# A change to a kernel

A Trainium2 kernel in raw Bass. Each change is traced through the code before it is run; then its result is given, and at the end why.

## The inputs

From the reference program:

~~~python
D_MODEL = 1024
BATCH = 1
SEQ = 1024
DEPTH = 1
DEC_BATCH = 1
DEC_SEQ = 32
PAST_LEN = 256
CHUNK = 64
MEM_LEN = 256
HG_HEADS = 4
HG_DIM = 128
HG_WIDTH = HG_HEADS * HG_DIM
FX_HEADS = 8
FX_DIM = 64
FX_WIDTH = FX_HEADS * FX_DIM
MIX_WIDTH = HG_WIDTH + FX_WIDTH
IN_COLS = 4 * HG_WIDTH + 3 * FX_WIDTH + FX_HEADS
Q_BLOCK = 128
XA_HEADS = 4
XA_DIM = D_MODEL // XA_HEADS
N_GROUPS = 4
EXPERTS_PER_GROUP = 8
N_EXPERTS = N_GROUPS * EXPERTS_PER_GROUP
TOP_K = 2
D_EXPERT = 512
ROW_BLOCK = 128
LN_EPS = 1e-5
RMS_EPS = 1e-6
DN_ALPHA = (2 * DEPTH) ** 0.25
DN_BETA = (8 * DEPTH) ** -0.25
kernel_name = 'hymba_style_hgrn2_fox_hmoe_stream_step'
F32 = jnp.float32
~~~

The reference program's inputs, by name, type and shape:

~~~text
x_prompt: float32 [1, 1024, 1024]
x_sample: float32 [1, 32, 1024]
cache_fox_k: float32 [1, 1, 256, 8, 64]
cache_fox_v: float32 [1, 1, 256, 8, 64]
cache_fox_logf: float32 [1, 1, 256, 8]
state_hgrn: float32 [1, 1, 4, 128, 128]
cache_mem_k: float32 [1, 1, 256, 4, 256]
cache_mem_v: float32 [1, 1, 256, 4, 256]
mem_prompt: float32 [1, 256, 1024]
w_in: float32 [1, 1024, 3592]
fox_fbias: float32 [1, 8]
hgrn_lb: float32 [2, 512]
hgrn_norm_g: float32 [1, 512]
w_out: float32 [1, 1024, 1024]
ln1_g: float32 [1, 1024]
ln1_b: float32 [1, 1024]
xa_wq: float32 [1, 1024, 1024]
xa_wk: float32 [1, 1024, 1024]
xa_wv: float32 [1, 1024, 1024]
xa_wo: float32 [1, 1024, 1024]
ln2_g: float32 [1, 1024]
ln2_b: float32 [1, 1024]
moe_w_group: float32 [1, 1024, 4]
moe_b_group: float32 [1, 4]
moe_w_expert: float32 [1, 1024, 32]
moe_b_expert: float32 [1, 32]
moe_w_gate: float32 [1, 32, 1024, 512]
moe_w_up: float32 [1, 32, 1024, 512]
moe_w_down: float32 [1, 32, 512, 1024]
ln3_g: float32 [1, 1024]
ln3_b: float32 [1, 1024]
~~~

## The kernel

This version passes the check below. Parts that the changes do not touch are left out, as marked.

~~~python
import numpy as np
import concourse.bass as bass
from concourse import mybir
from contextlib import ExitStack
F32 = mybir.dt.float32
I32 = mybir.dt.int32
U32 = mybir.dt.uint32
ALU = mybir.AluOpType
ACT = mybir.ActivationFunctionType
AX = mybir.AxisListType
P = 128
D = 1024
KD = D // P
SEQ, DEC = 1024, 32
T = SEQ + DEC
NT = (T + P - 1) // P
PAST, MEM = 256, 256
HH, HD = 4, 128
FH, FD = 8, 64
# ... lines 20 to 22 left out
DE = 512
KE = DE // P
# ... lines 25 to 27 left out
NB = NE + NOVER
ALPHA = 2.0 ** 0.25
LN_EPS, RMS_EPS = 1e-5, 1e-6
BANK = 512
# ... lines 32 to 35 left out
THIRD = T // 3
TQ = T // 4
C_HG, C_FX = HH * HD, FH * FD
def rows_of(t):
    return P if t < NT - 1 else DEC
def cols_of(t):
    return slice(t * P, t * P + rows_of(t))
def build(nc, io):
    ctx = ExitStack()
    with ctx:
        def sem(name):
            return ctx.enter_context(nc.semaphore(name))
# ... lines 48 to 56 left out
        ones = const(P)
        causal_add = const(P)
        keep_le = const(P)
        before = const(P)
# ... lines 61 to 68 left out
        lb = const(HH)
        lb1 = const(HH)
        gain = const(HH)
        nmax = const(4)
        rsum = const(4 * FH).rearrange("p (a h) -> p a h", h=FH)
        rinv = const(2 * FH).rearrange("p (a h) -> p a h", h=FH)
        ebend = const(HH * NT).rearrange("p (h c) -> p h c", c=NT)
# ... lines 76 to 91 left out
        eps_rms = const(1)
# ... lines 93 to 95 left out
        XT, W, MIX = 0, KD * T, KD * T + 8192
        R = MIX + KD * T
        def at(a, n):
            assert a + n <= ARENA, (a, n)
            return arena[:, a:a + n]
        def view(_at, names, **n):
            size = 1
            for v in n.values():
                size *= v
            return at(_at, size).rearrange(f"p ({names}) -> p {names}", **n)
        xT = view(XT, "k t", k=KD, t=T)
        wslot = [view(W + 4096 * s, "k n", k=KD, n=512) for s in range(2)]
        wrows = view(W, "k n", k=KD, n=D)
        mixT = view(MIX, "k t", k=KD, t=T)
        x_in = view(R, "t n", t=NT, n=D)
        qa = view(R, "h t", h=FH, t=T)
        fv = view(R + 8448, "t n", t=NT, n=C_FX)
# ... lines 113 to 118 left out
        fk = view(MIX, "t n", t=NT, n=C_FX)
# ... lines 120 to 122 left out
        small = MIX + 4608 + 3 * T
        lfc = at(small, PAST)
        dc = at(small + PAST, PAST)
# ... lines 126 to 140 stand in the diff
        mkT = view(R + 13312, "g j m", g=2, j=8, m=MEM)
        mvv = view(R + 17408, "g t n", g=2, t=2, n=D)
        x_res = view(R + 21504, "a n", a=2, n=D)
# ... lines 144 to 199 left out
        scrap = at(R + 9216, D)
        TAIL = [NT - 1] + list(range(NT - 1))
        psum = ctx.enter_context(nc.psum_tensor("psum", [P, 8 * BANK], F32))
# ... lines 203 to 209 stand in the diff
        cache_loaded = sem("cache_loaded")
        consts_ready = sem("consts_ready")
        pool_chain, dve_chain, act_chain = sem("pool_chain"), sem("dve_chain"), sem("act_chain")
# ... lines 213 to 220 left out
        f_ready, f_logged, b_ready = (sem(n) for n in ("f_ready", "f_logged", "b_ready"))
        k_ready = sem("k_ready")
        g_exped = sem("g_exped")
        arg_in_ready, arg_mid_ready, arg_end_ready = (sem(n) for n in ("arg_in_ready", "arg_mid_ready", "arg_end_ready"))
        arg_in_taken, exp_done = sem("arg_in_taken"), sem("exp_done")
        hA_dve, hA_pool = sem("hA_dve"), sem("hA_pool")
        state_in = [sem(f"state_in{i}") for i in range(2)]
        state_out = [sem(f"state_out{i}") for i in range(2)]
# ... lines 229 to 234 stand in the diff
        mem_rows_loaded, mem_loaded, mem_out = sem("mem_rows_loaded"), sem("mem_loaded"), sem("mem_out")
        xmax_ready, xexp_ready, xp_ready = sem("xmax_ready"), sem("xexp_ready"), sem("xp_ready")
# ... lines 237 to 251 left out
        fin_ready, mean_ready, centered = sem("fin_ready"), sem("mean_ready"), sem("centered")
        def banked(ps):
# ... lines 254 to 260 stand in the diff
                if b in bank_last:
                    _, _, c, n = jobs[bank_last[b]]
                    need[c] = max(need.get(c, 0), n + 1)
            for c, n in need.items():
                pe.wait_ge(evac[c], n)
            if consumer is not None:
                enter_job(key, banks, consumer)
            return psum[:, banks[0] * BANK:(banks[-1] + 1) * BANK]
        def enter_job(key, banks, consumer):
            assert key not in jobs
            jobs[key] = (len(jobs) + 1, banks, consumer, taken[consumer])
            taken[consumer] += 1
            for b in banks:
                bank_last[b] = key
        def filled(eng, key):
            n, banks, _, _ = jobs[key]
            eng.wait_ge(pe_done, n)
            return psum[:, banks[0] * BANK:(banks[-1] + 1) * BANK]
        def wait_count(eng, s, n):
            if not (isinstance(n, int) and n == 0):
                eng.wait_ge(s, n)
# ... lines 282 to 288 stand in the diff
            used[c] += 1
            ins.then_inc(evac[c], 1)
        def chain_of(eng, s):
            n = [0]
            def link(ins):
                n[0] += 1
                ins.then_inc(s, 1)
                eng.wait_ge(s, n[0])
# ... lines 297 to 299 left out
        off = {n: i * 512 for i, n in enumerate(("zq", "zf", "zi", "zg", "fq", "fk", "fv", "ff"))}
        def halves(w):
            v = w.rearrange("(k p) n -> p k n", p=P)
# ... lines 303 to 312 stand in the diff
            return W_ORDER.index(name) % 2
        def weights(eng, name):
            n = W_ORDER.index(name)
            eng.wait_ge(w_loaded[n % 2], 16 * (n // 2 + 1))
            return wslot[n % 2]
# ... lines 318 to 320 left out
        FOX_FIRST = [0, 5 * FH]
        FV_LATE = [1, NT - 1, 2, 3, 4, 5, 6, 7]
# ... lines 323 to 325 left out
        def key_blocks(i, h):
            if i < NT - 1:
                return [(ka[0:KX, h, j * P:(j + 1) * P], fv[:, j, h * FD:(h + 1) * FD], P) for j in range(i + 1)]
            return [(kac[0:KX, h, j * P:(j + 1) * P], fvc[:, j, h * FD:(h + 1) * FD], P) for j in range(2)] + \
                [(ka[0:KX, h, SEQ:T], fv[0:DEC, NT - 1, h * FD:(h + 1) * FD], DEC)]
# ... lines 331 to 336 stand in the diff
        def _(pe):
            mm = nc.tensor.matmul
# ... lines 339 to 341 left out
            def columns(key, banks, consumer, lhs, rhs):
                ps = free_banks(pe, key, banks, consumer)
                for k in range(KD):
                    for c in range(3):
                        last = mm(ps[:, c * BANK:c * BANK + THIRD], lhs(k), rhs[:, k, c * THIRD:(c + 1) * THIRD],
                                  start=(k == 0), stop=(k == KD - 1))
                last.then_inc(pe_done, 1)
            def rows(key, banks, consumer, lhs, rhs, n, width=512):
                ps = free_banks(pe, key, banks, consumer)
                q = width // 4
                for k in range(KD):
                    if n == DEC:
                        for j in range(4):
                            last = mm(ps[DEC * j:DEC * j + DEC, 0:q], lhs(k), rhs(k)[:, q * j:q * j + q],
                                      start=(k == 0), stop=(k == KD - 1))
                        continue
                    for c in range(width // 512):
                        last = mm(ps[0:n, c * 512:(c + 1) * 512], lhs(k), rhs(k)[:, c * 512:(c + 1) * 512],
                                  start=(k == 0), stop=(k == KD - 1))
                last.then_inc(pe_done, 1)
# ... lines 362 to 415 left out
            ring = [0]
            def values_quarter(t, quarter):
                key, n = ("FV", t), rows_of(t)
                bank = 3 if t != FV_LATE[-1] else 7
# ... lines 420 to 432 left out
            for p, (tiles, nbuf, banks, lag) in enumerate(FOX):
                steps = [(i, h) for i in tiles for h in range(FH)]
                for s in range(len(steps) + lag + 3):
# ... lines 436 to 465 left out
                    if 0 <= u < len(steps):
# ... lines 467 to 474 left out
                        bank = 6 + (FOX_FIRST[p] + u) // FH % 2
# ... lines 476 to 484 left out
                    if u >= 0 and u % FH == 0:
                        i, k = tiles[u // FH], FOX_FIRST[p] // FH + u // FH
                        pe.wait_ge(fo_ready, k + 1)
                        ps = free_banks(pe, ("OT", i), [4 + ring[0] % 2], "act")
                        ring[0] += 1
# ... lines 490 to 513 stand in the diff
                    o = c * P
# ... lines 515 to 535 stand in the diff
                    h, c = HG[s - 2]
# ... lines 537 to 543 stand in the diff
                        pe.wait_ge(state_in[h % 2], 16 * (h // 2 + 1))
                    elif c > 0:
                        emptied(pe, ("DS", s - 3))
# ... lines 547 to 555 stand in the diff
                    a = src[0:n, k:D:KD] if strided else src[0:n, k * P:(k + 1) * P]
                    last = turn(ps[:, k * P:k * P + n], a)
# ... lines 558 to 580 left out
            pe.wait_ge(hg_ready, HH)
# ... lines 582 to 616 left out
            ring = [0]
# ... lines 618 to 783 left out
        def _(sp):
            with nc.allow_non_contiguous_dma(reason="small parameters by column"):
                sp.dma_start(x_in[:, 0, :], io["x_prompt"][0, 0:P, :]).then_inc(x_loaded[0], 16)
                sp.dma_start(wslot[0], w_p[:, :, off["fk"]:off["fk"] + 512]).then_inc(w_loaded[0], 16)
# ... lines 788 to 804 left out
                sp.dma_start(wslot[1], w_p[:, :, off["fq"]:off["fq"] + 512]).then_inc(w_loaded[1], 16)
# ... lines 806 to 809 left out
            def load(name):
                n = W_ORDER.index(name)
                prev = W_LAST[W_ORDER[n - 2]]
                sp.wait_ge(pe_done, jobs[prev][0])
                if name[0:2] in ("wo", "xo"):
                    h = int(name[2])
                    src = halves(io["w_out"][0] if name[0:2] == "wo" else io["xa_wo"][0])[h]
                    dst = wrows[:, 4 * h:4 * h + 4, :]
                elif name[0] == "w":
                    src, dst = colhalf(io["xa_" + name[0:2]][0], int(name[2])), wslot[n % 2]
                else:
                    src, dst = w_p[:, :, off[name]:off[name] + 512], wslot[n % 2]
                sp.dma_start(dst, src).then_inc(w_loaded[n % 2], 16)
            load("fv")
            emptied(sp, ("FK", NT - 1))
            sp.dma_start(io["fox_k_p"].rearrange("(t p) n -> p t n", p=P), fk[:, 0:8, :]).then_inc(fk_out, 16)
            sp.dma_start(io["fox_k_s"], fk[0:DEC, 8, :]).then_inc(fk_out, 16)
            sp.wait_ge(ones_rows, 3)
            sp.wait_ge(decay_ready, 1)
            emptied(sp, ("XT", NT - 1, 1))
            emptied(sp, ("XT", NT - 1, 0))
# ... lines 831 to 867 stand in the diff
            for t in range(NT):
                if t >= 2:
                    emptied(sp, ("YO", t - 2))
# ... lines 871 to 873 left out
            sp.wait_ge(pe_done, jobs[("YO", NT - 1)][0])
# ... lines 875 to 896 left out
            sp.wait_ge(pe_done, jobs[("XS", NT - 1)][0])
            sp.dma_start(wd[1], down_w[1]).then_inc(wd_in[1], 16)
            x2_out(NT - 2)
            sp.wait_ge(pe_done, jobs[("XO", NT - 1)][0])
            sp.dma_start(gu[0][:, 0], gate_w[0]).then_inc(wg_in[0], 16)
            sp.wait_ge(pe_done, jobs[("YX", NT - 1)][0])
# ... lines 903 to 906 left out
            sp.wait_ge(pe_done, jobs[("RT", NT - 1)][0])
# ... lines 908 to 964 left out
        def _(act):
            A = nc.scalar.activation
            link = chain_of(act, act_chain)
            def copy_job(key, out, src):
                take(A(out, src, ACT.Copy), key)
# ... lines 970 to 985 left out
            A(lbr[:, :, :], lbr[:, :, :], ACT.Exp).then_inc(lb_exped, 1)
            act.wait_ge(ff_nabs, 1)
            A(ffe[0:FH, :], ffe[0:FH, :], ACT.Exp).then_inc(ff_exped, 1)
            act.wait_ge(ff_exped, 1)
            A(ffe[0:FH, :], ffe[0:FH, :], ACT.Ln, bias=1.0).then_inc(ff_logged, 1)
# ... lines 991 to 1001 left out
            for p, (tiles, nbuf, _, lag) in enumerate(FOX):
                steps = [(i, h) for i in tiles for h in range(FH)]
                for s in range(len(steps) + lag + 3):
                    if s < len(steps):
# ... lines 1006 to 1008 left out
                        if s >= nbuf:
                            key = ("PT", p, s - nbuf, 1)
                            act.wait_ge(pe_done, jobs[key if key in jobs else ("PT", p, s - nbuf, 0)][0])
# ... lines 1012 to 1022 left out
                    if u >= 0 and u % FH == 0:
                        i = tiles[u // FH]
                        ps = filled(act, ("OT", i)).rearrange("p (b t) -> p b t", t=P)
                        if p == 0 and u == 0:
# ... lines 1027 to 1073 stand in the diff
                if 0 <= s - 2 < len(HG):
# ... lines 1075 to 1090 stand in the diff
                A(rstd[0:n, u % 2:u % 2 + 1], lnv[0:n, u % 2:u % 2 + 1], ACT.Exp, scale=-0.5).then_inc(rstd_ready, 1)
            for i in range(2):
                act.wait_ge(state_out[i], 32 * HH // 2)
# ... lines 1094 to 1111 left out
            for s in range(NT + 3):
                if s < NT:
# ... lines 1114 to 1116 left out
                    if s >= 2:
                        act.wait_ge(pe_done, jobs[("XPT", s - 2)][0])
                    for h in range(XH):
                        last = A(xp[0:n, s % 2, h, :], ps[0:n, h * MEM:(h + 1) * MEM], ACT.Exp, scale=XD ** -0.5,
                                 bias=xmx[0:n, s % 2, h:h + 1], accum_out=xsm[0:n, s % 2, h:h + 1])
# ... lines 1122 to 1135 left out
            A(gl, gl, ACT.Exp).then_inc(route_exped, 1)
            A(vals[:, 4, :], vals[:, 4, :], ACT.Exp).then_inc(route_exped, 1)
# ... lines 1138 to 1215 left out
        def _(dve):
            V = nc.vector
            link = chain_of(dve, dve_chain)
            TS, TT, STT = V.tensor_scalar, V.tensor_tensor, V.scalar_tensor_tensor
            def copy_job(key, out, src):
                take(V.tensor_copy(out, src), key)
            def copy_rows(key, out, n):
                ps = filled(dve, key)
                if n == DEC:
                    for j in range(4):
                        last = V.tensor_copy(out[:, j * P:(j + 1) * P], ps[DEC * j:DEC * j + DEC, 0:P])
                    take(last, key)
                else:
                    copy_job(key, out, ps[0:n, :])
# ... lines 1230 to 1254 left out
            dve.wait_ge(evac["dve"], jobs[("LC",)][3] + 1)
# ... lines 1256 to 1263 left out
            TS(ffe[0:FH, :], ffz[0:FH, :], -1.0, None, ALU.mult).then_inc(decay_ready, 1)
# ... lines 1265 to 1269 left out
            for p, (tiles, nbuf, _, lag) in enumerate(FOX):
                steps = [(i, h) for i in tiles for h in range(FH)]
                for s in range(len(steps) + lag + 3):
# ... lines 1273 to 1295 left out
                    if 0 <= u < len(steps) and u % FH == 0:
# ... lines 1297 to 1302 left out
                        if k >= 2:
                            before_last = (FOX[0][0] + FOX[1][0])[k - 2]
                            dve.wait_ge(pe_done, jobs[("OT", before_last)][0])
                        take(TT(fo[0:nq, k % 2, :].rearrange("p (h d) -> p h d", d=FD), ps[0:nq, :, :],
# ... lines 1307 to 1333 stand in the diff
                TT(o[:, :, 64:P], b[:, :, 64:P], mid, ALU.subtract).then_inc(arg_mid_ready, 1)
            def clamp_arg(h):
                dve.wait_ge(arg_in_taken, h + 1)
                a = hA[h % 2][:, Q_IN, :]
# ... lines 1338 to 1343 stand in the diff
                    q = hq[:, h, 0:SEQ].rearrange("p (c l) -> p c l", l=P)[:, :, 64:P]
                    TT(o, o, q, ALU.mult)
                elif piece == 1:
# ... lines 1347 to 1372 stand in the diff
                    ps = filled(dve, ("SC", s))
                    if n == P:
# ... lines 1375 to 1378 left out
                if 0 <= s - 1 < len(HG):
# ... lines 1380 to 1382 left out
                    if c == 0:
                        if h >= 2:
                            dve.wait_ge(state_out[h % 2], 32 * (h // 2))
                        take(V.tensor_copy(S[:, 1, :], ps[:, 0:P]), ("DS", s - 1))
                    elif c < NT - 1:
                        dve.wait_ge(evac["dve"], jobs[("DS", s - 2)][3] + 1)
                        take(STT(S[:, c + 1, :], S[:, c, :], ebend[:, h, c:c + 1], ps[:, 0:P], ALU.mult, ALU.add), ("DS", s - 1))
# ... lines 1390 to 1408 stand in the diff
                ps = filled(dve, key)
                if n == DEC:
# ... lines 1411 to 1416 left out
                dve.wait_ge(evac["dve"], jobs[key][3] + 1)
                norm(u, t, ln_par[:, par, :], ln_par[:, par + 1, :])
            def norm(u, t, g, b):
# ... lines 1420 to 1425 left out
                STT(y, y, meanvar[0:n, u % 2, 0:1], g[0:n, :], ALU.subtract, ALU.mult).then_inc(normed, 1)
                dve.wait_ge(normed, u + 1)
                dve.wait_ge(rstd_ready, u + 1)
                STT(y, y, rstd[0:n, u % 2:u % 2 + 1], b[0:n, :], ALU.mult, ALU.add).then_inc(ln_ready, 1)
# ... lines 1430 to 1442 left out
            v, a, _, mask = big
# ... lines 1444 to 1625 left out
            def spilled(j, b, turn_n):
# ... lines 1627 to 1635 left out
                for a in range(NS):
                    n, s_a = 12 * j + 4 * NE + 4 * a, sg[:, a, :]
                    gate, up = (psum[:, (3 * b + a) * BANK + m * P:(3 * b + a) * BANK + m * P + P] for m in range(2))
# ... lines 1639 to 1658 left out
            for u in range(NT + 2):
                if u < NT:
# ... lines 1661 to 1670 left out
                    STT(y, y, ALPHA, pair, ALU.mult, ALU.add).then_inc(sum_ready, 1)
# ... lines 1672 to 1685 left out
        def _(pool):
            Q = nc.gpsimd
            link = chain_of(pool, pool_chain)
            Q.memset(zeros, 0.0).then_inc(zeros_ready, 1)
# ... lines 1690 to 1700 left out
            Q.memset(eps_rms, RMS_EPS).then_inc(consts_ready, 1)
# ... lines 1702 to 1707 left out
            Q.tensor_copy(keep_int, keep_le).then_inc(consts_ready, 1)
            pool.wait_ge(consts_ready, 2)
            Q.memset(ka[FD:KX, :, :], 1.0).then_inc(ones_rows, 1)
            Q.memset(kac[FD:KX, :, :], 1.0).then_inc(ones_rows, 1)
            pool.wait_ge(pe_done, jobs[("XT", NT - 1, 1)][0])
            Q.memset(qa[FD:KX, :, :], 1.0).then_inc(ones_rows, 1)
# ... lines 1714 to 1727 stand in the diff
                    .then_inc(arg_in_taken, 1)
                Q.tensor_tensor(H[:, K_END, 0:SEQ].rearrange("p (c l) -> p c l", l=P),
                                whole[:, :, P - 1:P].to_broadcast([P, 8, P]), whole, ALU.subtract)
                Q.tensor_tensor(H[:, K_END, SEQ:T], bs[:, DEC - 1:DEC].to_broadcast([P, DEC]), bs, ALU.subtract)\
                    .then_inc(arg_end_ready, 1)
# ... lines 1733 to 1747 stand in the diff
            Q.iota(e_iota, [[1, NE]], base=0, channel_multiplier=0, allow_small_or_imprecise_dtypes=True)
            Q.iota(e_rev, [[-1, NE]], base=NE, channel_multiplier=0, allow_small_or_imprecise_dtypes=True)
# ... lines 1750 to 1752 left out
            Q.memset(logits, 0.0).then_inc(consts_ready, 1)
# ... lines 1754 to 1814 left out
~~~

## The check

Each version is built for the chip and then run in the instruction-level simulator with its race detector on. The run must end, and the outputs must be finite and agree with the reference within bounds. A version can fail by a data race, a semaphore race, a deadlock, NaN or inf, wrong values, a read of memory that it has not written, or a refusal by the build. The simulator fills memory that was never written with NaN and refuses most reads of bytes that still belong to an earlier tile.

## Change 1, to the kernel above

~~~diff
--- before.py
+++ after.py
@@ -126,15 +126,15 @@
         lfc_in = view(small + 2 * PAST, "t n", t=2, n=FH)
         probs = [view(MIX, "a n", a=a, n=2 * D // a) for a in (4, 2)]
         probsT = [view(MIX + 2 * D, "a b t", a=a, b=16 // a, t=P) for a in (4, 2)]
-        hq = view(R, "h t", h=HH, t=T)
-        hk = view(R + 4224, "h t", h=HH, t=T)
-        hb = view(R + 8448, "h t", h=HH, t=T)
-        hv = view(R + 12672, "t n", t=NT, n=C_HG)
-        hA = [view(a, "i t", i=5, t=T) for a in (R + 17280, XT)]
-        tmp = at(R + 22560, T)
-        scT = view(R + 23616, "a t", a=3, t=P)
-        keT = view(R + 24000, "a t", a=3, t=P)
-        states = view(XT + 5 * T, "a c e", a=2, c=10, e=HD)
+        hq = mixT
+        hv = view(R, "t n", t=NT, n=C_HG)
+        hk = view(R + 4608, "a t", a=2, t=T)
+        hb = view(R + 6720, "a t", a=2, t=T)
+        hA = [view(a, "i t", i=5, t=T) for a in (R + 8832, R + 14112)]
+        tmp = at(R + 19392, T)
+        scT = view(R + 20448, "a t", a=3, t=P)
+        keT = view(R + 20832, "a t", a=3, t=P)
+        states = view(R + 23552, "a c e", a=2, c=10, e=HD)
         Q_IN, K_IN, Q_ALL, MIDDLE, K_END = range(5)
         x1 = view(R, "t n", t=NT, n=D)
         ln_par = view(R + 9216, "i n", i=4, n=D)
@@ -203,7 +203,7 @@
         x2_dram = nc.dram_tensor("x2_rows", [T, D], F32, kind="Internal").ap()
         y_dram = nc.dram_tensor("y_blocks", [NB * C, D], F32, kind="Internal").ap()
         pe_done = sem("pe_done")
-        evac = {"act": sem("act_evac"), "dve": sem("dve_evac")}
+        evac = {"act": sem("act_evac"), "dve": sem("dve_evac"), "gate": sem("gate_evac")}
         x_loaded = [sem(f"x_loaded{i}") for i in range(4)]
         w_loaded = [sem(f"w_loaded{i}") for i in range(2)]
         par_loaded = sem("par_loaded")
@@ -229,6 +229,7 @@
         fv_out = sem("fv_out")
         silu_step = sem("silu_step")
         sq_ready, rms_ready, hg_ready = sem("sq_ready"), sem("rms_ready"), sem("hg_ready")
+        ro_ready, gated = sem("ro_ready"), sem("gated")
         res_loaded = [sem(f"res_loaded{i}") for i in range(2)]
         lnp_loaded, ln3_loaded = sem("lnp_loaded"), sem("ln3_loaded")
         pre_ln, var_ready, rstd_ready, normed, ln_ready = (sem(n) for n in ("pre_ln", "var_ready", "rstd_ready", "normed", "ln_ready"))
@@ -254,7 +255,7 @@
             return ps.rearrange("p (b n) -> p b n", n=BANK)[:, :, 0:THIRD]
         def thirds(x):
             return x.rearrange("p (b n) -> p b n", n=THIRD)
-        jobs, bank_last, taken = {}, {}, {"act": 0, "dve": 0}
+        jobs, bank_last, taken = {}, {}, {"act": 0, "dve": 0, "gate": 0}
         def free_banks(pe, key, banks, consumer):
             need = {}
             for b in banks:
@@ -282,7 +283,7 @@
         def emptied(eng, key):
             _, _, c, n = jobs[key]
             eng.wait_ge(evac[c], n + 1)
-        used = {"act": 0, "dve": 0}
+        used = {"act": 0, "dve": 0, "gate": 0}
         def take(ins, key):
             _, _, c, n = jobs[key]
             assert used[c] == n, (key, used[c], n)
@@ -303,10 +304,10 @@
             return v[:, 0:4, :], v[:, 4:8, :]
         def colhalf(w, s):
             return w.rearrange("(p k) n -> p k n", k=KD)[:, :, s * 512:(s + 1) * 512]
-        W_ORDER = ["fk", "fq", "fv", "zf", "zq", "zg", "zi", "wo1", "wo0", "wk0", "wk1", "wv0", "wv1",
+        W_ORDER = ["fk", "fq", "fv", "zi", "zf", "zq", "zg", "wo1", "wo0", "wk0", "wk1", "wv0", "wv1",
                    "wq0", "wq1", "xo1", "xo0"]
-        W_LAST = {"fk": ("FK", NT - 1), "fq": ("FQ", 3), "fv": ("FV", NT - 2), "zf": ("ZF", 3), "zq": ("ZQ", 3),
-                  "zg": ("ZG", 3), "zi": ("ZI", NT - 1), "wo1": ("YO", NT - 2), "wo0": ("YO", NT - 1),
+        W_LAST = {"fk": ("FK", NT - 1), "fq": ("FQ", 3), "fv": ("FV", NT - 2), "zf": ("ZF", 3, 2), "zq": ("ZQ", 3, 2),
+                  "zg": ("ZG", 3, 2), "zi": ("ZI", NT - 1), "wo1": ("YO", NT - 2), "wo0": ("YO", NT - 1),
                   "wk0": ("MK", 1, 0), "wk1": ("MK", 1, 1), "wv0": ("MV", 1, 0), "wv1": ("MV", 1, 1),
                   "wq0": ("QP", 3), "wq1": ("QP", 7)}
         def slot_of(name):
@@ -331,6 +332,18 @@
         def score_cols(i):
             return (i + 1) * P if i < NT - 1 else PAST + DEC
         HG = [(h, c) for h in range(HH) for c in range(NT)]
+        HALVES = [(name, m, c, half) for name, m in
+                  [(n, m) for m in range(HH) for n in ("ZF", "ZQ")] + [("ZG", m) for m in range(HH)]
+                  for c in range(3) for half in range(2)]
+        PER_HEAD = 12
+        def hg_step(u):
+            steps = [s for s in range(len(HG) + 2) if PER_HEAD + 5 + 4 * s // 3 == u]
+            return steps[0] if steps else None
+        def hg_head(u, r):
+            h = (u - r) // PER_HEAD
+            return h if (u - r) % PER_HEAD == 0 and 0 <= h < HH else None
+        def third(c):
+            return slice(c * THIRD, (c + 1) * THIRD)
         PAIR = [psum[:, 2 * i * BANK:2 * i * BANK + D] for i in range(4)]
         block = ctx.enter_context(nc.Block())
         @block.tensor
@@ -490,24 +503,12 @@
                         for j in range(4):
                             last = turn(ps[:, j * P:j * P + rows_of(i)], fo[0:rows_of(i), k % 2, j * P:(j + 1) * P])
                         last.then_inc(pe_done, 1)
-            for name in ("zf", "zq", "zg"):
-                w = weights(pe, name)
-                for m in range(4):
-                    columns((name.upper(), m), [[0, 1, 2], [3, 4, 5]][m % 2], "act" if name == "zf" else "dve",
-                            lambda k: w[:, k, m * P:(m + 1) * P], xT)
-            w = weights(pe, "zi")
+            w_zi = weights(pe, "zi")
             for t in range(NT):
-                rows(("ZI", t), [6 + t % 2], "dve", lambda k: xT[:, k, cols_of(t)], lambda k: w[:, k, :], rows_of(t))
+                rows(("ZI", t), [t % 4], "dve", lambda k: xT[:, k, cols_of(t)], lambda k: w_zi[:, k, :], rows_of(t))
             def hg_state(h, c):
                 return states[:, h % 2, {0: None, NT - 1: 9}.get(c, c), :] if c else None
-            def hg_norm(h):
-                pe.wait_ge(sq_ready, h + 1)
-                ps = free_banks(pe, ("SS", h), [0, 1, 2], "act")
-                for c in range(3):
-                    last = mm(ps[:, c * BANK:c * BANK + THIRD], ones, tmp[:, c * THIRD:(c + 1) * THIRD],
-                              start=True, stop=True)
-                last.then_inc(pe_done, 1)
-            for s in range(len(HG) + 2):
+            def hg_pe(s):
                 if s < len(HG):
                     h, c = HG[s]
                     A, n = hA[h % 2], rows_of(c)
@@ -515,21 +516,22 @@
                     if c == 0:
                         pe.wait_ge(hA_dve, h + 1)
                         pe.wait_ge(hA_pool, h + 1)
-                    ps = free_banks(pe, ("SC", s), [s % 2], "dve")
+                    ps = free_banks(pe, ("SC", s), [4], "dve")
                     half = min(n, 64)
                     last = mm(ps[0:half, 0:half], A[:, K_IN, o:o + half], A[:, Q_IN, o:o + half], start=True, stop=True)
                     if n == P:
                         mm(ps[0:64, 64:P], A[:, MIDDLE, o:o + 64], A[:, MIDDLE, o + 64:o + P], start=True, stop=True)
                         last = mm(ps[64:P, 64:P], A[:, K_IN, o + 64:o + P], A[:, Q_IN, o + 64:o + P], start=True, stop=True)
                     last.then_inc(pe_done, 1)
-                    ps = free_banks(pe, ("KE", s), [2 + s % 2], "act")
+                    ps = free_banks(pe, ("KE", s), [5], "act")
                     turn(ps[0:n, 0:P], A[:, K_END, o:o + n]).then_inc(pe_done, 1)
                 if 0 <= s - 1 < len(HG):
                     h, c = HG[s - 1]
                     n = rows_of(c)
                     emptied(pe, ("KE", s - 1))
-                    emptied(pe, ("ZI", NT - 1))
-                    ps = free_banks(pe, ("DS", s - 1), [4 + s % 2], "dve")
+                    if s == 1:
+                        emptied(pe, ("ZI", NT - 1))
+                    ps = free_banks(pe, ("DS", s - 1), [6], "dve")
                     mm(ps[:, 0:P], keT[0:n, (s - 1) % 3, :], hv[0:n, c, h * HD:(h + 1) * HD], start=True, stop=True)\
                         .then_inc(pe_done, 1)
                 if 0 <= s - 2 < len(HG):
@@ -537,7 +539,7 @@
                     n = rows_of(c)
                     A = hA[h % 2]
                     emptied(pe, ("SC", s - 2))
-                    ps = free_banks(pe, ("HO", s - 2), [6 + s % 2], "act")
+                    ps = free_banks(pe, ("HO", s - 2), [7], "act")
                     last = mm(ps[:, 0:n], hv[0:n, c, h * HD:(h + 1) * HD], scT[0:n, (s - 2) % 3, 0:n],
                               start=True, stop=(c == 0))
                     if c == NT - 1:
@@ -547,9 +549,30 @@
                     if c:
                         last = mm(ps[:, 0:n], hg_state(h, c), A[:, Q_ALL, c * P:c * P + n], start=False, stop=True)
                     last.then_inc(pe_done, 1)
-                    if c == 1 and h > 0:
-                        hg_norm(h - 1)
-            hg_norm(HH - 1)
+            ring = [0]
+            def next_bank():
+                ring[0] += 1
+                return ring[0] % 4
+            for u, (name, m, c, half) in enumerate(HALVES):
+                if (name, m, c, half) in (("ZF", 0, 0, 0), ("ZQ", 0, 0, 0), ("ZG", 0, 0, 0)):
+                    w_z = {**(w_z if u else {}), name: weights(pe, name.lower())}
+                if half == 0:
+                    bank = next_bank()
+                    free_banks(pe, None, [bank], None)
+                for k in range(4 * half, 4 * half + 4):
+                    last = mm(psum[:, bank * BANK:bank * BANK + THIRD], w_z[name][:, k, m * P:(m + 1) * P],
+                              xT[:, k, third(c)], start=(k == 0), stop=(k == KD - 1))
+                if half == 1:
+                    enter_job((name, m, c), [bank], "gate" if name == "ZG" else "act")
+                    last.then_inc(pe_done, 1)
+                if hg_step(u) is not None:
+                    hg_pe(hg_step(u))
+                h = hg_head(u, 32)
+                if h is not None:
+                    pe.wait_ge(sq_ready, h + 1)
+                    for c3 in range(3):
+                        ps = free_banks(pe, ("SS", h, c3), [(ring[0] + 1 + c3) % 4], "act")
+                        mm(ps[:, 0:THIRD], ones, hA[h % 2][:, K_IN, third(c3)], start=True, stop=True).then_inc(pe_done, 1)
             def turn_rows(key, banks, consumer, src, n, strided=True):
                 ps = free_banks(pe, key, banks, consumer)
                 for k in range(KD):
@@ -831,37 +854,40 @@
             sp.dma_start(qa[FD:FD + 1, :, :], ffz[0:FH, :]).then_inc(decay_placed, 16)
             sp.dma_start(ka[FD + 1:FD + 2, :, :], ffe[0:FH, :]).then_inc(decay_placed, 16)
             sp.dma_start(kac[FD + 1:FD + 2, :, :], dc[0:FH, :]).then_inc(decay_placed, 16)
-            load("zf")
+            load("zi")
             emptied(sp, ("FV", NT - 2))
             sp.dma_start(io["fox_v_p"].rearrange("(t p) n -> p t n", p=P), fv[:, 0:8, :]).then_inc(fv_out, 16)
             sp.dma_start(io["fox_v_s"], fv[0:DEC, 8, :]).then_inc(fv_out, 16)
-            load("zq")
+            load("zf")
             emptied(sp, ("LF",))
             store(io["logf_p"].rearrange("(t p) n -> p t n", p=P), lf_out[:, 0:8, :])
             store(io["logf_s"], lf_out[0:DEC, 8, :])
-            load("zg")
-            load("zi")
+            load("zq")
             state_src = io["state_hgrn"][0, 0]
+            def state_load(h):
+                sp.dma_start(states[:, h % 2, 9, :], state_src[h]).then_inc(state_in[h % 2], 16)
             def states_out(h):
                 emptied(sp, ("DS", h * NT + NT - 1))
                 sp.dma_start(io["state_p"][h], states[:, h % 2, 8, :]).then_inc(state_out[h % 2], 16)
                 sp.dma_start(io["state_s"][h], states[:, h % 2, 0, :]).then_inc(state_out[h % 2], 16)
-            for h in range(HH):
-                if h < 2:
-                    sp.wait_ge(pe_done, jobs[("ZI", NT - 1)][0])
-                else:
-                    sp.wait_ge(pe_done, jobs[("HO", (h - 2) * NT + NT - 1)][0])
-                    emptied(sp, ("DS", (h - 2) * NT + NT - 1))
-                sp.dma_start(states[:, h % 2, 9, :], state_src[h]).then_inc(state_in[h % 2], 16)
-                if h >= 1:
-                    states_out(h - 1)
-                if h == 0:
-                    load("wo1")
-                    load("wo0")
-            states_out(HH - 1)
+            state_load(0)
+            state_load(1)
+            states_out(0)
+            sp.wait_ge(pe_done, jobs[("HO", NT - 1)][0])
+            state_load(2)
+            load("zg")
+            states_out(1)
+            sp.wait_ge(pe_done, jobs[("HO", 2 * NT - 1)][0])
+            state_load(3)
+            load("wo1")
+            states_out(2)
+            states_out(3)
+            load("wo0")
             sp.wait_ge(hg_ready, HH)
             for i, n in enumerate(("ln1_g", "ln1_b", "ln2_g", "ln2_b")):
                 sp.dma_start(ln_par[:, i, :], io[n].to_broadcast([P, D])).then_inc(lnp_loaded, 16)
+            for i in range(2):
+                sp.wait_ge(state_out[i], 32 * HH // 2)
             sp.dma_start(mem_in, io["mem_prompt"][0].rearrange("(t p) n -> p t n", p=P)).then_inc(mem_rows_loaded, 16)
             def rows_in(t):
                 return io["x_prompt"][0, t * P:(t + 1) * P, :] if t < NT - 1 else io["x_sample"][0]
@@ -1027,47 +1053,26 @@
                             act.wait_ge(decay_placed, 48)
                             emptied(act, ("LF",))
                         copy_job(("OT", i), mixT[:, 4:8, cols_of(i)], ps[:, :, 0:rows_of(i)])
-            for m in range(HH):
-                ps = filled(act, ("ZF", m))
-                take(A(thirds(hk[:, m, :]), banked(ps), ACT.Exp, scale=-1.0), ("ZF", m))
-            def log_f(h):
-                act.wait_ge(f_ready, h + 1)
-                A(hb[:, h, :], hk[:, h, :], ACT.Ln).then_inc(f_logged, 1)
-            def gate_exp(m):
-                ps = filled(act, ("ZG", m))
-                if m:
-                    act.wait_ge(evac["dve"], jobs[("ZG", m - 1)][3] + 1)
-                A(thirds(tmp), banked(ps), ACT.Exp, scale=-1.0).then_inc(g_exped, 1)
             def head_exp(h, piece):
-                H = hA[h % 2]
+                H, b = hA[h % 2], hb[:, h % 2, :]
                 if piece == 0:
                     act.wait_ge(arg_mid_ready, h + 1)
                     A(H[:, MIDDLE, 0:SEQ], H[:, MIDDLE, 0:SEQ], ACT.Exp).then_inc(exp_done, 1)
                 elif piece == 1:
-                    A(ebend[:, h, 0:NT - 1], hb[:, h, P - 1:SEQ:P], ACT.Exp)
-                    A(ebend[:, h, NT - 1:NT], hb[:, h, T - 1:T], ACT.Exp)
-                    A(H[:, Q_ALL, :], hb[:, h, :], ACT.Exp).then_inc(exp_done, 1)
+                    A(ebend[:, h, 0:NT - 1], b[:, P - 1:SEQ:P], ACT.Exp)
+                    A(ebend[:, h, NT - 1:NT], b[:, T - 1:T], ACT.Exp)
+                    A(H[:, Q_ALL, :], b, ACT.Exp).then_inc(exp_done, 1)
                 elif piece == 2:
                     act.wait_ge(arg_end_ready, h + 1)
                     A(H[:, K_END, :], H[:, K_END, :], ACT.Exp).then_inc(exp_done, 1)
                 elif piece == 3:
                     act.wait_ge(arg_in_ready, h + 1)
+                    if h >= 2:
+                        act.wait_ge(ro_ready, h - 1)
                     A(H[:, K_IN, :], H[:, Q_IN, :], ACT.Exp, scale=-1.0).then_inc(exp_done, 1)
                 else:
                     A(H[:, Q_IN, :], H[:, Q_IN, :], ACT.Exp).then_inc(exp_done, 1)
-            act.wait_ge(fv_out, 32)
-            for h in range(HH):
-                log_f(h)
-            for h in range(HH):
-                gate_exp(h)
-            for piece in range(5):
-                head_exp(0, piece)
-            def rms(h):
-                ps = filled(act, ("SS", h))
-                take(A(thirds(tmp), banked(ps), ACT.Ln, bias=eps_rms, scale=1.0 / HD), ("SS", h))
-                emptied(act, ("SS", h))
-                A(tmp, tmp, ACT.Exp, scale=-0.5).then_inc(rms_ready, 1)
-            for s in range(len(HG) + 2):
+            def hg_act(s):
                 if s < len(HG):
                     n = rows_of(HG[s][1])
                     copy_job(("KE", s), keT[0:n, s % 3, :], filled(act, ("KE", s))[0:n, 0:P])
@@ -1075,16 +1080,44 @@
                     h, c = HG[s - 2]
                     n = rows_of(c)
                     copy_job(("HO", s - 2), hq[:, h, c * P:c * P + n], filled(act, ("HO", s - 2))[:, 0:n])
-                    if c == 1 and h > 0:
-                        rms(h - 1)
                     if c == NT - 1:
                         act.wait_ge(evac["act"], jobs[("HO", s - 2)][3] + 1)
-                        if h > 0:
-                            act.wait_ge(hg_ready, h)
-                        A(tmp, hq[:, h, :], ACT.Square).then_inc(sq_ready, 1)
-                if s < len(HG) and HG[s][0] + 1 < HH and 3 <= HG[s][1] <= 7:
-                    head_exp(HG[s][0] + 1, HG[s][1] - 3)
-            rms(HH - 1)
+                        A(hA[h % 2][:, K_IN, :], hq[:, h, :], ACT.Square).then_inc(sq_ready, 1)
+            act.wait_ge(fv_out, 32)
+            for u, (name, m, c, half) in enumerate(HALVES):
+                if half == 1:
+                    ps = filled(act, (name, m, c))[:, 0:THIRD]
+                    if name == "ZF":
+                        if m >= 2 and c == 0:
+                            act.wait_ge(hA_pool, m - 1)
+                        take(A(hk[:, m % 2, third(c)], ps, ACT.Exp, scale=-1.0), (name, m, c))
+                    elif name == "ZQ":
+                        copy_job((name, m, c), hq[:, m, third(c)], ps)
+                    else:
+                        if m:
+                            act.wait_ge(gated, 3 * (m - 1) + c + 1)
+                        A(tmp[:, third(c)], ps, ACT.Exp, scale=-1.0).then_inc(g_exped, 1)
+                if hg_step(u) is not None:
+                    hg_act(hg_step(u))
+                h = hg_head(u, 7)
+                if h is not None:
+                    act.wait_ge(f_ready, h + 1)
+                    if h >= 2:
+                        act.wait_ge(arg_end_ready, h - 1)
+                    A(hb[:, h % 2, :], hk[:, h % 2, :], ACT.Ln).then_inc(f_logged, 1)
+                for r, pieces in ((10, (0, 1)), (11, (2,)), (12, (3,)), (13, (4,))):
+                    h = hg_head(u, r)
+                    if h is not None:
+                        for piece in pieces:
+                            head_exp(h, piece)
+                h = hg_head(u, 32)
+                if h is not None:
+                    root = hA[h % 2][:, K_IN, :]
+                    for c3 in range(3):
+                        ps = filled(act, ("SS", h, c3))[:, 0:THIRD]
+                        take(A(root[:, third(c3)], ps, ACT.Ln, bias=eps_rms, scale=1.0 / HD), ("SS", h, c3))
+                    emptied(act, ("SS", h, 2))
+                    A(root, root, ACT.Exp, scale=-0.5).then_inc(rms_ready, 1)
             def ln_scale(u, n):
                 act.wait_ge(var_ready, u + 1)
                 link(A(lnv[0:n, u % 2:u % 2 + 1], meanvar[0:n, u % 2, 1:2], ACT.Ln, bias=eps_ln[0:n, :]))
@@ -1307,27 +1340,32 @@
                                 rinv[0:nq, k % 2, :].unsqueeze(2).to_broadcast([nq, FH, FD]), ALU.mult), ("O", i))
                         emptied(dve, ("O", i))
                         V.tensor_copy(rinv[0:1, k % 2, 0:1], rinv[0:1, k % 2, 0:1]).then_inc(fo_ready, 1)
-            for m in range(HH):
-                k = hk[:, m, :]
-                emptied(dve, ("ZF", m))
-                link(TS(k, k, 1.0, None, ALU.add))
-                link(V.reciprocal(k, k))
-                TS(k, k, lb1[:, m:m + 1], lb[:, m:m + 1], ALU.mult, ALU.add).then_inc(f_ready, 1)
-            for m in range(HH):
-                copy_job(("ZQ", m), thirds(hq[:, m, :]), banked(filled(dve, ("ZQ", m))))
-                dve.wait_ge(f_logged, m + 1)
-                TS(hk[:, m, :], hk[:, m, :], -1.0, 1.0, ALU.mult, ALU.add).then_inc(k_ready, 1)
+            dve.wait_ge(fv_out, 32)
+            V.memset(scT, 0.0)
+            for t in range(NT):
+                n = rows_of(t)
+                copy_rows(("ZI", t), hv[0:n, t, :], n)
+            def forget_third(h, c):
+                f = hk[:, h % 2, third(c)]
+                emptied(dve, ("ZF", h, c))
+                link(TS(f, f, 1.0, None, ALU.add))
+                link(V.reciprocal(f, f))
+                last = TS(f, f, lb1[:, h:h + 1], lb[:, h:h + 1], ALU.mult, ALU.add)
+                if c == 2:
+                    last.then_inc(f_ready, 1)
+            def keys_and_sums(h):
+                k = hk[:, h % 2, :]
+                dve.wait_ge(f_logged, h + 1)
+                TS(k, k, -1.0, 1.0, ALU.mult, ALU.add).then_inc(k_ready, 1)
                 for c in range(NT):
-                    b = hb[:, m, cols_of(c)]
+                    b = hb[:, h % 2, cols_of(c)]
                     last = V.tensor_tensor_scan(b, one_col.to_broadcast([P, rows_of(c)]), b, 0.0, ALU.mult, ALU.add)
                 last.then_inc(b_ready, 1)
             def middle_arg(h):
                 dve.wait_ge(b_ready, h + 1)
-                if h == 1:
-                    dve.wait_ge(pe_done, jobs[("ZI", NT - 1)][0])
                 if h >= 2:
                     dve.wait_ge(pe_done, jobs[("HO", (h - 2) * NT + NT - 1)][0])
-                b = hb[:, h, 0:SEQ].rearrange("p (c l) -> p c l", l=P)
+                b = hb[:, h % 2, 0:SEQ].rearrange("p (c l) -> p c l", l=P)
                 o = hA[h % 2][:, MIDDLE, 0:SEQ].rearrange("p (c l) -> p c l", l=P)
                 mid = b[:, :, 63:64].to_broadcast([P, 8, 64])
                 TT(o[:, :, 0:64], mid, b[:, :, 0:64], ALU.subtract)
@@ -1338,6 +1376,7 @@
                 TS(a, a, CLAMP, -CLAMP, ALU.min, ALU.max).then_inc(arg_in_ready, 1)
             def query(h, piece):
                 H = hA[h % 2]
+                emptied(dve, ("ZQ", h, 2))
                 dve.wait_ge(exp_done, 5 * h + (1, 2, 5)[piece])
                 if piece == 0:
                     o = H[:, MIDDLE, 0:SEQ].rearrange("p (c l) -> p c l", l=P)[:, :, 64:P]
@@ -1347,26 +1386,22 @@
                     TT(H[:, Q_ALL, :], H[:, Q_ALL, :], hq[:, h, :], ALU.mult)
                 else:
                     TT(H[:, Q_IN, :], H[:, Q_IN, :], hq[:, h, :], ALU.mult).then_inc(hA_dve, 1)
-            middle_arg(0)
-            clamp_arg(0)
-            for m in range(HH):
-                dve.wait_ge(g_exped, m + 1)
-                ps = filled(dve, ("ZG", m))
-                link(TS(tmp, tmp, 1.0, None, ALU.add))
-                link(V.reciprocal(tmp, tmp))
-                take(STT(thirds(mixT[:, m, :]), banked(ps), gain[:, m:m + 1], thirds(tmp), ALU.mult, ALU.mult), ("ZG", m))
-            dve.wait_ge(fv_out, 32)
-            for t in range(NT):
-                n = rows_of(t)
-                copy_rows(("ZI", t), hv[0:n, t, :], n)
-                if t in (1, 2, 3):
-                    query(0, t - 1)
-            link(V.memset(scT, 0.0))
             def read_out(h):
                 dve.wait_ge(rms_ready, h + 1)
-                link(TT(hq[:, h, :], hq[:, h, :], tmp, ALU.mult))
-                TT(mixT[:, h, :], mixT[:, h, :], hq[:, h, :], ALU.mult).then_inc(hg_ready, 1)
-            for s in range(len(HG) + 2):
+                TT(hq[:, h, :], hq[:, h, :], hA[h % 2][:, K_IN, :], ALU.mult).then_inc(ro_ready, 1)
+                dve.wait_ge(ro_ready, h + 1)
+            def gate_third(m, c):
+                g = tmp[:, third(c)]
+                dve.wait_ge(g_exped, 3 * m + c + 1)
+                link(TS(g, g, 1.0, None, ALU.add))
+                link(V.reciprocal(g, g))
+                ps = filled(dve, ("ZG", m, c))[:, 0:THIRD]
+                take(STT(g, ps, gain[:, m:m + 1], g, ALU.mult, ALU.mult), ("ZG", m, c))
+                emptied(dve, ("ZG", m, c))
+            def gate_head(m, c):
+                last = TT(mixT[:, m, third(c)], mixT[:, m, third(c)], tmp[:, third(c)], ALU.mult)
+                last.then_inc(gated, 1)
+            def hg_dve(s):
                 if s < len(HG):
                     h, c = HG[s]
                     n = rows_of(c)
@@ -1390,19 +1425,30 @@
                     else:
                         dve.wait_ge(state_in[h % 2], 16 * (h // 2 + 1))
                         take(STT(S[:, 0, :], S[:, 9, :], ebend[:, h, c:c + 1], ps[:, 0:P], ALU.mult, ALU.add), ("DS", s - 1))
-                if 0 <= s - 2 < len(HG):
-                    h, c = HG[s - 2]
-                    if c == 1 and h > 0:
-                        read_out(h - 1)
-                if s < len(HG) and HG[s][0] + 1 < HH:
-                    h, c = HG[s]
-                    if c == 2:
-                        middle_arg(h + 1)
-                    elif c == 4:
-                        clamp_arg(h + 1)
-                    elif c in (5, 6, 8):
-                        query(h + 1, (5, 6, 8).index(c))
+            for u in range(len(HALVES) + 1):
+                if hg_step(u) is not None:
+                    hg_dve(hg_step(u))
+                for c in range(3):
+                    h = hg_head(u, 2 * c + 2)
+                    if h is not None:
+                        forget_third(h, c)
+                for r, work in ((8, keys_and_sums), (9, middle_arg), (11, clamp_arg), (34, read_out)):
+                    h = hg_head(u, r)
+                    if h is not None and (work is not read_out or h < HH - 1):
+                        work(h)
+                for piece in range(3):
+                    h = hg_head(u, 12 + piece)
+                    if h is not None:
+                        query(h, piece)
+                if u >= 2 and HALVES[u - 1][0] == "ZG" and HALVES[u - 1][3] == 1:
+                    _, m, c, _ = HALVES[u - 1]
+                    gate_third(m, c)
+                    if m < HH - 1:
+                        gate_head(m, c)
+                        if c == 2:
+                            V.tensor_copy(rinv[0:1, 0, 0:1], rinv[0:1, 0, 0:1]).then_inc(hg_ready, 1)
             read_out(HH - 1)
+            TT(mixT[:, HH - 1, :], mixT[:, HH - 1, :], tmp, ALU.mult).then_inc(hg_ready, 1)
             def add_and_norm(u, t, key, res, par):
                 n = rows_of(t)
                 y = x1[0:n, t, :]
@@ -1714,14 +1760,12 @@
             def keys_args(h):
                 H, n = hA[h % 2], NT
                 pool.wait_ge(b_ready, h + 1)
-                if h == 1:
-                    pool.wait_ge(pe_done, jobs[("ZI", NT - 1)][0])
                 if h >= 2:
                     pool.wait_ge(pe_done, jobs[("HO", (h - 2) * NT + NT - 1)][0])
-                b = hb[:, h, 0:SEQ]
+                b = hb[:, h % 2, 0:SEQ]
                 half = b.rearrange("p (c l) -> p c l", l=64)
                 whole = b.rearrange("p (c l) -> p c l", l=P)
-                bs = hb[:, h, SEQ:T]
+                bs = hb[:, h % 2, SEQ:T]
                 Q.tensor_tensor(H[:, Q_IN, 0:SEQ].rearrange("p (c l) -> p c l", l=64), half,
                                 half[:, :, 31:32].to_broadcast([P, 16, 64]), ALU.subtract)
                 Q.tensor_tensor(H[:, Q_IN, SEQ:T], bs, bs[:, 15:16].to_broadcast([P, DEC]), ALU.subtract)\
@@ -1733,15 +1777,15 @@
             def keys(h):
                 H = hA[h % 2]
                 o = H[:, MIDDLE, 0:SEQ].rearrange("p (c l) -> p c l", l=P)[:, :, 0:64]
-                k = hk[:, h, 0:SEQ].rearrange("p (c l) -> p c l", l=P)[:, :, 0:64]
+                k = hk[:, h % 2, 0:SEQ].rearrange("p (c l) -> p c l", l=P)[:, :, 0:64]
                 pool.wait_ge(exp_done, 5 * h + 1)
                 Q.tensor_tensor(o, o, k, ALU.mult)
                 pool.wait_ge(exp_done, 5 * h + 3)
-                Q.tensor_tensor(H[:, K_END, :], H[:, K_END, :], hk[:, h, :], ALU.mult)
+                Q.tensor_tensor(H[:, K_END, :], H[:, K_END, :], hk[:, h % 2, :], ALU.mult)
                 pool.wait_ge(exp_done, 5 * h + 4)
-                Q.tensor_tensor(H[:, K_IN, :], H[:, K_IN, :], hk[:, h, :], ALU.mult).then_inc(hA_pool, 1)
-            pool.wait_ge(k_ready, HH)
+                Q.tensor_tensor(H[:, K_IN, :], H[:, K_IN, :], hk[:, h % 2, :], ALU.mult).then_inc(hA_pool, 1)
             for h in range(HH):
+                pool.wait_ge(k_ready, h + 1)
                 keys_args(h)
                 keys(h)
             pool.wait_ge(pe_done, jobs[("MT", 1)][0])
~~~

### Trace

1. Hunks in order.
- Views: `hq = mixT`; `hv` R..R+4608; two-slot `hk` R+4608..6720 and `hb` 6720..8832; `hA` 8832..14112..19392; `tmp` to 20448; `scT` to 20832; `keT` to 21216; `states` R+23552..26112.
- Semaphores: evac `gate`, `ro_ready`, `gated`.
- `W_ORDER`/`W_LAST`: zi moves before zf, zq, zg.
- Helpers: `HALVES`, `hg_step`, `hg_head`, `third`.
- PE: ZI in banks 0-3; SC, KE, DS, HO in banks 4, 5, 6, 7; projections by thirds in a ring of banks 0-3; SS in three ring banks.
- SP: loads, state loads and stores reordered.
- ACT, DVE: per-u schedules. Pool: `h % 2` indices, a per-head `k_ready` wait.

2. Schedule numbers. `HALVES` has 4*12 + 4*6 = 72 entries. `hg_step` gives u = 17 + (4s)//3: s=0 at 17, s=10 at 30, s=19 at 42, s=28 at 54, s=37 at 66. The values are distinct and below 72, so all 38 steps run on PE, ACT and DVE. SS falls at 32, 44, 56, 68, two after each head's last HO.

3. Weights. Slots: zi 1, zf 0, zq 1, zg 0, wo1 1, wo0 0. `load` waits on the entry two earlier: zi on ("FQ",3), zf on ("FV",7), zq on ("ZI",8), zg on ("ZF",3,2), wo1 on ("ZQ",3,2), wo0 on ("ZG",3,2). Each is the last reader of its slot and each key exists. Does SP reach zg before PE needs it at u=48? SP first waits for DS 8 (u=29), HO 8 (u=30) and ZF(3,2) (u=41). None depends on zg.

4. Job counters. In an odd u PE enters the projection job, then KE and HO; ACT takes them in that order. At u=32 a projection is open in its bank, and SS uses `(ring[0] + 1 + c3) % 4`, the other three. SS enters before the open job, and ACT takes SS at 32, the projection at 33. DVE takes ZI, then SC and DS; ZG counts on `gate`, so its different place in DVE order cannot break the assert.

5. Could the SS banks block? At u=68 the third bank holds ZG(3,0), finished at 67 and taken by DVE at 68 in `gate_third`. That needs `g_exped` 10 from ACT at 67, which needs `gated` 7 from DVE at 62. DVE's hg_dve(37) at 66 issues nothing. No cycle. At u=56 the corresponding ZG(1,0) is taken by DVE at 56, needing `gated` 1 from u=50.

6. Head 0 preparation. ZF thirds are evacuated at 1, 3, 5; DVE at 2, 4, 6; Ln at 7; keys and sums at 8; `middle_arg` at 9; ACT pieces at 10 to 13; queries at 12 to 14. `query` waits for ("ZQ",0,2), evacuated at 11. PE asks for `hA_dve` 1 at 17. Head 3 is the same shifted by 36: query at 50, PE s=27 at 53. Each wait points to an earlier u or, in the evacuations, to PE's job in the same u.

7. Reuse of `hk` and `hb` for head 2. ACT writes `hk[0]` at u=25 after `act.wait_ge(hA_pool, m - 1)` = 1, Pool's last read of it. Ln writes `hb[0]` at 31 after `arg_end_ready` 1, Pool's last read; DVE's read came through `arg_mid_ready`, already waited on by ACT. Closed; head 3 uses 2 and 2.

8. Reuse of `hA` and the K_IN root. Square at u=30 overwrites K_IN after HO 8, which PE finishes after SC 8; the Trainium skill's TensorE page says matmuls complete in program order. SS reads it at 32; Ln writes each third only after that third's SS. `read_out(0)` at DVE 34 reads it and increments `ro_ready`; ACT piece 3 of head 2, u=36, waits `ro_ready` 1. Pool and DVE write Q_IN, K_END and MIDDLE only after HO 8. Q_ALL written by ACT follows `arg_mid_ready` 3, which follows HO 8. Nothing is left open.

9. `hq` in `mixT`. ACT writes ZQ; DVE reads it in `query`; HO overwrites columns after `hA_dve`, PE and the fill. `read_out` follows Square through `rms_ready` and waits on its own `ro_ready` before `gate_head`. Gate heads 0, 1, 2 begin at 50, 56, 62, after read-outs at 34, 46, 58. Head 3 is multiplied after the loop, when all three gate thirds are in `tmp`. `hg_ready` reaches 4.

10. `tmp`. ACT writes third c for m>=1 after `gated` 3(m-1)+c+1; DVE reads after `g_exped` 3m+c+1. Both counts are in order. The STT has one PSUM operand, which VectorE allows. ACT's PSUM read precedes `g_exped`, so ACT and DVE do not meet in that bank.

11. Early writes over FOX data. `V.memset(scT, 0.0)` comes without a ZI wait. Could PE still read keys there? DVE's last FOX job took the last ("O", i), which PE finishes after all scores and value products; only transposes of `fo` remain. The `hv` copies wait for ZI, after everything in FOX. `fv_out` is waited on by DVE and ACT, and Pool inherits it through `k_ready`. The dropped `link` on the memset is covered, for PE's reads, by DVE's order before the SC evacuation PE waits on and, for DVE's own later writes of `scT`, by the `link` waits in `forget_third`; SC's unwritten quarter stays zero.

12. `scT` and `keT` slots: SC s filled implies HO s-3 done, and KE s filled implies DS s-3 done. Single banks 4 to 7 wait on the previous evacuation through `free_banks`.

13. States. `state_load(0)` follows `load("zq")`, hence ZI 8 and all FOX PE reads. `state_load(2)` follows `states_out(0)` (DS 8 emptied) and HO 8, the two readers of slot 9. DVE at DS 18 waits `state_out[0]` 32, at DS 27 `state_out[1]` 32; the next stores follow those waits, so no increments mix. The added SP wait of 64 guards `mem_in`.

14. Later views. `ln_par` at R+9216 overlaps `hA[0]`, but SP waits `hg_ready` 4, after its readers. `x_res` at R+21504..23552 touches neither `keT` nor `states`.

15. Left out: ARENA's value (new end R+26112, 51200 words), what else occupied R+24384 upward in FOX, and the `fk_out` wait before `mixT` is overwritten. ACT already overwrote part of `fk` in OT.

16. Weighing. No printed line opens a race, cycle or miscount. The riskiest new access is K_IN serving as the squared root, closed by `act.wait_ge(ro_ready, h - 1)`. The residual risk lies in the unprinted arena size and occupants. The forecast is a pass.

Verdict before the run: it passes the check (chance of passing: 80 in 100).

### Result

The version passed the check.

## Why change 1 passed

A near version deadlocked:

~~~text
DeadlockException: Deadlock detected!
simulate(): machine quiescent with 46 timeline(s) still parked — deadlock:
  core 0 I-10042: parked on SemWait { wait: SyncWait { sync_type: semaphore, id: 100, ant_name: Some("pe_done"), wait_mode: sem_ge_imm, wait_value: Some(479), wait_reg: None }, receive_overhead_ns: 35 }
  core 0 I-2625: parked on SemWait { wait: SyncWait { sync_type: semaphore, id: 103, ant_name: Some("gate_evac"), wait_mode: sem_ge_imm, wait_value: Some(5), wait_reg: None }, receive_overhead_ns: 29 }
[cut]
~~~

From that version to this one:

~~~diff
--- before.py
+++ after.py
@@ -572,5 +572,5 @@
                     pe.wait_ge(sq_ready, h + 1)
                     for c3 in range(3):
-                        ps = free_banks(pe, ("SS", h, c3), [next_bank()], "act")
+                        ps = free_banks(pe, ("SS", h, c3), [(ring[0] + 1 + c3) % 4], "act")
                         mm(ps[:, 0:THIRD], ones, hA[h % 2][:, K_IN, third(c3)], start=True, stop=True).then_inc(pe_done, 1)
             def turn_rows(key, banks, consumer, src, n, strided=True):
~~~

The place that could most easily have broken is the projection ring around the SS jobs. At u=56, ZG(1,1) opens in a bank b. SS then takes the other three through `[(ring[0] + 1 + c3) % 4]`, without moving `ring[0]`. So at u=58 ZG(1,2) takes b+1, SS(2,0)'s bank, which ACT empties at its own u=56.

The near version called `next_bank()` three times there, so the next projection at u=58 came back to b, still holding ZG(1,1). `free_banks` then makes PE wait for `gate_evac` 5, since ZG(1,1) is gate job 4 counted from 0. DVE takes ZG(1,1) in `gate_third` at u=58, but only after `hg_dve(31)`, because 17 + 4*31//3 = 58. That waits for PE's `hg_pe(31)`, which PE issues after the blocked matmuls. The cycle is closed.

The message's `gate_evac` 5 on I-2625 fits PE's wait. For I-10042 on `pe_done` 479 the left-out jobs prevent a recount, and the message names no engines.

The deciding rule comes from the code: PE must not wait, before its step at u, for a gate evacuation that DVE makes after its own step at u.

In the passing version ZG(1,1)'s bank returns only at u=64.

On a chip. No chip run of this version is shown, and a pass in the simulator leaves that open.

The trace in hindsight. The forecast was right. Steps 4 and 5 came nearest: step 4 states that SS uses "the other three" banks, and step 5 shows that SS itself gets the last of them at u=56 and u=68. Neither asks which bank the next projection takes after SS, at u=58, and that is where the near version stopped; step 16 instead names K_IN as the riskiest access. Step 11's "only transposes of `fo` remain" rests on left-out FOX lines, and its claim that SC's unwritten quarter stays zero rests on the left-out lines of the SC evacuation in `hg_dve`. The pass settles, in the simulator, the doubts of step 15 over arena size, the earlier occupants and `fk_out`.

To carry over. When extra jobs borrow banks of a ring, check which bank the next regular job gets afterwards, and whether its evacuation stands behind a step of another engine that needs work which the waiting engine has yet to issue.
